# A change to a kernel

A Trainium2 kernel in raw Bass. Each change is traced through the code before it is run; then its result is given, and at the end why.

## The inputs

From the reference program:

~~~python
D_MODEL = 1024
BATCH = 1
SEQ = 512
DEPTH = 2
DEC_BATCH = 8
DEC_SEQ = 16
PAST_LEN = 256
CHUNK = 64
Q_BLOCK = 128
N_EVEN = (DEPTH + 1) // 2
N_ODD = DEPTH // 2
ALPHA = (2 * DEPTH) ** 0.25
BETA = (8 * DEPTH) ** -0.25
EPS = 1e-5
NEG_INF = -1e30
MLA_HEADS = 8
Q_LORA = 256
KV_LORA = 128
MLA_NOPE_DIM = 64
MLA_ROPE_DIM = 32
MLA_QK_DIM = MLA_NOPE_DIM + MLA_ROPE_DIM
MLA_V_DIM = 64
MLA_ROPE_THETA = 10000.0
MLA_W = MLA_HEADS * MLA_V_DIM
DIFF_HEADS = 4
DIFF_HD = 64
DIFF_ROT = DIFF_HD // 4
ROPE_THETA = 500000.0
DIFF_W = DIFF_HEADS * 2 * DIFF_HD
SB_HEADS = 16
SB_HD = 64
SB_W = SB_HEADS * SB_HD
EVEN_SECTIONS = (Q_LORA, KV_LORA, MLA_ROPE_DIM, MLA_W, DIFF_W, DIFF_W, DIFF_W, DIFF_W)
EVEN_IN = Q_LORA + KV_LORA + MLA_ROPE_DIM + MLA_W + 4 * DIFF_W
EVEN_OUT = MLA_W + DIFF_W
DV_START = Q_LORA + KV_LORA + MLA_ROPE_DIM + MLA_W + 2 * DIFF_W
kernel_name = 'hybrid_stream_mla_diff_stickbreak_step'
~~~

The reference program's inputs, by name, type and shape:

~~~text
x_prompt: float32 [1, 512, 1024]
x_sample: float32 [8, 16, 1024]
cache_mla_ckv: float32 [1, 8, 256, 128]
cache_mla_krope: float32 [1, 8, 256, 32]
cache_diff_k: float32 [1, 8, 256, 4, 2, 64]
cache_diff_v: float32 [1, 8, 256, 4, 128]
cache_sb_k: float32 [1, 8, 256, 16, 64]
cache_sb_v: float32 [1, 8, 256, 16, 64]
w_in_even: float32 [1, 1024, 2976]
q_norm_g: float32 [1, 256]
w_uq: float32 [1, 256, 768]
kv_norm_g: float32 [1, 128]
w_uk: float32 [1, 128, 8, 64]
w_uv: float32 [1, 128, 8, 64]
diff_lambda_q: float32 [1, 2, 64]
diff_lambda_k: float32 [1, 2, 64]
diff_subln_g: float32 [1, 128]
w_out_even: float32 [1, 1024, 1024]
ln_even_g: float32 [1, 1024]
ln_even_b: float32 [1, 1024]
w_in_odd: float32 [1, 1024, 4096]
w_out_odd: float32 [1, 1024, 1024]
ln_odd_g: float32 [1, 1024]
ln_odd_b: float32 [1, 1024]
~~~

## The kernel

This version passes the check below. Parts that the changes do not touch are left out, as marked.

~~~python
from contextlib import ExitStack
import math
import numpy as np
import concourse.bass as bass
from concourse import mybir
F32 = mybir.dt.float32
BF16 = mybir.dt.bfloat16
ALU = mybir.AluOpType
ACT = mybir.ActivationFunctionType
AX_X = mybir.AxisListType.X
P = 128
D = 1024
KD = D // P
SEQ, STREAMS, NEW, PAST = 512, 8, 16, 256
PT_TILES = SEQ // P
TILES = PT_TILES + 1
S_TILE = PT_TILES
TOK = TILES * P
CKV_SLOTS = 2
STAGES = 3
F32R = mybir.dt.float32r
MASKS = 2 * P + NEW
SMALL = 13
ALPHA = 4 ** 0.25
EPS = 1e-5
MH, NOPE, ROT, MV = 8, 64, 32, 64
QK = NOPE + ROT
QL, KVL = 256, 128
SEC_A = QL + KVL + ROT
DH, HD, DROT = 4, 64, 16
MLA_W = MH * MV
DIFF_W = DH * 2 * HD
LAM_INIT = 0.8 - 0.6 * math.exp(-0.3 * 0)
MLA_SCALE = QK ** -0.5
HEAD_SCALE = HD ** -0.5
GROUPS, GH = 4, 4
GW = GH * HD
DIFF_ROWS = DH * 2 * NEW
QUAD = 2 * NEW
def pipeline(steps, fillers, place, after=None, ahead=None):
    jobs, done, later = [], 0, {}
    turns = len(steps) + 3
    def between(i, here):
        nonlocal done
        if place != here:
            return []
        want = len(fillers) * (i + 1) // turns
        out = [job for bundle in fillers[done:want] for job in bundle]
        done = want
        return later.pop(i, []) + out if place == "end" else out + later.pop(i, [])
    for job in (ahead(steps[0]) if ahead else []):
# ... lines 52 to 73 left out
COST = {"k": 2.9, "v": 2.9, "q": 3.5, "g": 3.5, "out": 2.8, "kT": 0.25, "xT": 0.5}
def cost(bundle):
    return sum(COST.get(job[0], 0.0) for job in bundle)
def share(bundles, room):
    total, out, i, spent = sum(map(cost, bundles)), [], 0, 0.0
    for k in range(len(room)):
        want, turn = total * sum(room[:k + 1]) / sum(room), []
        while i < len(bundles) and (k == len(room) - 1 or spent + cost(bundles[i]) / 2 <= want):
            spent += cost(bundles[i])
            turn.append(bundles[i])
            i += 1
        out.append(turn)
    return out
ROOM = {"3": 0.8, "0": 1.3, "S": 1.0, "2": 0.8, "1": 1.1}
def stick_pipeline(steps, fills, after):
    jobs, later = [], {}
    samples = [j for j, s in enumerate(steps) if s[0] == "BS"]
    for i in range(len(steps) + 3):
        now = steps[i] if i < len(steps) else None
        fill = fills[i] if i < len(fills) else []
        if now and (i == 0 or now[1] != steps[i - 1][1]):
            jobs.append(("gblocks", now[1]))
        if now:
            jobs.append(("score", now))
        for bundle in fill[:1]:
            jobs += bundle
        if 2 <= i < len(steps) + 2:
            s = steps[i - 2]
            jobs.append(("turn", s))
            if s[0] == "B":
                jobs.append(("turn2", s))
        for bundle in fill[1:]:
            jobs += bundle
        for j in samples:
            if i == max([j - 2, 0] + [k for k in samples if k < j]):
                jobs += [("cacheT",) + steps[j] + (k,) for k in range(2)]
        jobs += later.pop(i, [])
        if i >= 3:
            s = steps[i - 3]
            jobs.append(("value", s))
            for turns_on, job in after(s):
                later.setdefault(i + turns_on, []).append(job)
        if 1 <= i <= len(steps):
            jobs.append(("weigh", steps[i - 1]))
        if now:
            jobs.append(("stick", now))
    for i in sorted(later):
        jobs += later[i]
    return jobs
def mingle(prompt, samples):
    n = len(prompt) // len(samples)
    return [s for i, one in enumerate(samples) for s in prompt[i * n:(i + 1) * n] + [one]]
HALF = 256
QUARTERS = 4
SECTIONS = [name + i for name in ("A", "G", "dk", "dv", "dq", "gd", "out00", "out01") for i in "01"]
# ... lines 129 to 131 left out
def convert(*sections):
    return [("cvt", QUARTERS * SECTIONS.index(s) + k) for s in sections for k in range(QUARTERS)]
def beside(bundles, conversions):
    n = len(bundles)
    return [b + conversions[len(conversions) * i // n:len(conversions) * (i + 1) // n] for i, b in enumerate(bundles)]
def flat_jobs(bundles):
    return [job for bundle in bundles for job in bundle]
COMPLETE = (1, 2, 3)
def out_blocks(job):
    _, layer, part, t, _ = job
    if part == 0:
        return range(0, 4)
    if layer == 0 or t in COMPLETE:
        return range(4, 8)
    return range(4, 6) if part == 1 else range(6, 8)
def last_part(layer, t):
    return 1 if layer == 0 or t in COMPLETE else 2
def make_schedule():
    tiles = range(TILES)
    jobs = [("xT", 0, t, h) for t in tiles for h in range(2)] + convert("A0", "A1")
# ... lines 152 to 164 left out
    fill = [[("clear",), ("dk", 0)]]
# ... lines 166 to 171 left out
    steps = mingle([("M", t, h) for t in range(PT_TILES) for h in range(MH)], [("MS", b) for b in range(STREAMS)])
    jobs += pipeline(steps, fill, "end", ahead=lambda s: [("cacheT",) + s] if s[0] == "MS" else [])
    jobs += [("dqT", S_TILE), ("dqT", 0), ("om",), ("qblocks",)]
    fill = []
# ... lines 176 to 179 left out
    steps = mingle([("D", t, h) for t in range(PT_TILES) for h in range(DH)], [("DS", b) for b in range(STREAMS)])
# ... lines 181 to 183 left out
        after=lambda s: [(1, ("dsT", s[1]))] if s[0] == "DS" else [(1, ("post", s[1]))] if s[2] == DH - 1 else [])
# ... lines 185 to 189 left out
    jobs += [("out", 0, 0, t, 0) for t in tiles[2:]]
    jobs += flat_jobs(beside([[("out", 0, 0, t, 1)] for t in tiles[2:]], convert("out010")))
    jobs += flat_jobs(beside([[("out", 0, 1, t, 0)] for t in tiles[:2]], convert("out011")))
    for t in tiles:
        if t > 1:
            jobs += [("out", 0, 1, t, 0)]
        if t == S_TILE:
            jobs += convert("k0")
        jobs += [("out", 0, 1, t, 1), ("ln", 0, t)] + ([("shift", 0, t - 1)] if t else [])
        if t > 2:
            jobs += [("xT", 1, t - 3, 0), ("xT", 1, t - 3, 1)]
    jobs += [("shift", 0, S_TILE)]
    def project(g):
        if g:
            keys = [[("k", g, 0)]] + [[("k", g, t), ("kT", g, t - 1)] for t in tiles[1:]]
        else:
            keys = [[("k", g, 0), ("xT", 1, 2, 0), ("xT", 1, 2, 1)], [("k", g, 1), ("kT", g, 0), ("xT", 1, 3, 0), ("xT", 1, 3, 1)],
                    [("k", g, 2), ("kT", g, 1)], [("k", g, 3), ("kT", g, 2)]]
        fill = beside(keys, convert(f"v{g}"))
        values = [[("v", g, t)] for t in tiles]
        if g:
            values[0] += [("kT", g, S_TILE)]
            fill += beside(values, convert(f"q{g}"))
        else:
            fill += values[:2] + [[("kT", g, 3), ("xT", 1, S_TILE, 0), ("xT", 1, S_TILE, 1), ("k", g, S_TILE)]]
            values[2] += [("kT", g, S_TILE)]
            fill += beside(values[2:], convert(f"q{g}"))
        fill += beside([[("q", g, blk, part)] for blk in range(2) for part in range(2)], convert(f"g{g}"))
        gates = [[("g", g, 0, 0)], [("g", g, 0, 1), ("sig", g, 0)], [("g", g, 1, 0), ("silu", g, 0)], [("g", g, 1, 1), ("sig", g, 1)]]
        return fill + beside(gates, convert(f"k{g + 1}" if g + 1 < GROUPS else "out100")) + [[("silu", g, 1)]]
    jobs += flat_jobs(project(0))
    steps, fills, last = [], [], (GROUPS - 1, STREAMS // 2 - 1)
    for g in range(GROUPS):
        if g + 1 < GROUPS:
            order = [(3, 0), (0, 0), (2, 0), (1, 0), (3, 1), (0, 1), (2, 1), (1, 1)]
            steps += mingle([("B", g, t, blk) for t, blk in order], [("BS", g, p) for p in range(STREAMS // 2)])
            fills += share(project(g + 1), [ROOM[s] for s in ("3", "0", "S", "2", "1", "S", "3", "0", "S", "2", "1", "S")])
        else:
            for p, t in enumerate((3, 2, 1, 0)):
                steps += [("BS", g, p), ("B", g, t, 0), ("B", g, t, 1)]
            fill = [[("ocvt", 0), ("ocvt", 1)], [("ocvt", 2), ("ocvt", 3)]]
            fill += beside([[("out", 1, 0, t, 0)] for t in tiles], convert("out101"))
            fill += beside([[("out", 1, 0, t, 1)] for t in tiles], convert("out110") + [("ocvt", 4), ("ocvt", 5)])
            fill += beside([[("out", 1, 1, t, 0)] for t in (S_TILE, 3)], convert("out111"))
            fill += [[("out", 1, 1, 3, 1), ("ln", 1, 3)], [("out", 1, 1, S_TILE, 1)], [("shift", 1, 3), ("out", 1, 1, 2, 0)]]
            fill += [[("out", 1, 1, 2, 1), ("ln", 1, 2)], [("out", 1, 1, 0, 0)], [("shift", 1, 2), ("out", 1, 1, 0, 1)]]
            fill += [[("out", 1, 1, 1, 0)], [("out", 1, 1, 1, 1), ("ln", 1, 1), ("shift", 1, 1)]]
            fills += share(fill, [1.0] * 15)
    jobs += stick_pipeline(
        steps, fills,
        lambda s: [(1, ("bsT", s[1], s[2]))] + ([(2, ("otile", S_TILE))] if s[1:] == last else []) if s[0] == "BS"
        else [(1, ("otile", s[2]))] if s[1] == GROUPS - 1 and s[3] == 1 else [])
    for t in (S_TILE, 0):
        jobs += [("out", 1, 2, t, 0), ("out", 1, 2, t, 1), ("ln", 1, t)]
    jobs += [("shift", 1, S_TILE), ("shift", 1, 0)]
    return jobs
SLOTS = {"pair0": (0, 1), "pair1": (2, 3), "turn0": (4,), "turn1": (5,), "value0": (6,), "proj0": (7,),
         "score0": (0,), "score1": (1,), "turn2": (2,), "proj1": (3,)}
SHARED = ("turn0", "turn1", "value0", "proj0")
PLAIN = {"score": ("score0", "score1"), "other": SHARED + ("proj1", "turn2")}
PAIRED = {"score": ("pair0", "pair1"), "other": SHARED}
RING_OF = {k: "score" for k in ("score", "score2")}
# ... lines 252 to 254 left out
def sections_of(job):
    kind = job[0]
    if kind in ("A", "G", "dv"):
        return [f"{kind}{job[2]}"]
    if kind in ("dk", "dq", "gd"):
        return [kind + "0", kind + "1"]
    if kind in ("k", "v", "q", "g"):
        return [f"{kind}{job[1]}"]
    if kind == "out":
        return [f"out{job[1]}{min(job[2], 1)}{job[4]}"]
    return []
def assign_banks(schedule):
    pairs = [i for i, j in enumerate(schedule) if j[0] == "score" and j[1][0] in ("B", "BS")]
    uses, turns, holder, where = {s: 0 for s in SLOTS}, {}, {}, {}
    for i, job in enumerate(schedule):
        ring = RING_OF.get(job[0])
        if ring:
            slots = (PAIRED if pairs[0] <= i <= pairs[-1] else PLAIN)[ring]
            n = turns.get(slots, 0)
            turns[slots] = n + 1
            slot = slots[n % len(slots)]
# ... lines 276 to 281 left out
def turn_blocks(step):
    if step[0] in ("M", "D"):
        return [(j * P, P) for j in range(step[1] + 1)]
    if step[0] == "B":
        return [(j * P, P) for j in range(step[2] + 1)]
    return [(0, P), (P, P), (PAST, NEW)]
def width(step):
    a, n = turn_blocks(step)[-1]
    return a + n
def trunk_kernel(nc, a, out):
    schedule = make_schedule()
    where = assign_banks(schedule)
    steps = [j[1] for j in schedule if j[0] == "score"]
# ... lines 295 to 298 left out
    def sem(name):
        return ctx.enter_context(nc.semaphore(name))
    def alloc(stack, name, shape, dt=F32):
        return stack.enter_context(nc.sbuf_tensor(name, [P] + shape, dt))
    with ctx:
        def sb(name, shape, dt=F32):
            return alloc(ctx, name, shape, dt)
        x_sb = sb("x_sb", [TILES, D])
# ... lines 307 to 321 left out
        stats = sb("stats", [2, 8])
        stats2 = sb("stats2", [2, 8])
        coef = sb("coef", [2, 8])
        bn = sb("bn", [2, 6])
        mv = sb("mv", [2, 2])
        rstd = sb("rstd", [2, 1])
        minus_half = sb("minus_half", [10])
# ... lines 329 to 331 left out
        gates = alloc(l0, "gates", [TILES, MLA_W])
# ... lines 333 to 372 left out
        gains = [lat_flat[:, 0:D], lat_flat[:, D:2 * D]]
# ... lines 374 to 378 left out
        l1 = ExitStack()
        v_n = alloc(l1, "v_n", [2, TILES, GW])
        k_n = alloc(l1, "k_n", [2, GW])
        kT = alloc(l1, "kT", [2, 2, TOK])
        qT1 = alloc(l1, "qT1", [2, 2, TOK])
        gT = alloc(l1, "gT", [2, 2, TOK])
        probs1 = alloc(l1, "probs1", [3, 2, 512])
        oT = alloc(l1, "oT", [KD, TOK])
        qblk1 = alloc(l1, "qblk1", [STREAMS, 2, QUAD])
        k_c = alloc(l1, "k_c", [2, 2, GW])
        v_c = alloc(l1, "v_c", [2, 2, GW])
        k_cT = alloc(l1, "k_cT", [2, 2, PAST])
        wT1 = flat(work8).rearrange("p (s a n) -> p s a n", s=2, a=2)
        gtmp = flat(probs)[:, 0:TOK]
        newv1 = flat(probs)[:, 1024:1536].rearrange("p (a n) -> p a n", a=2)
        gains1 = [kT[:, 0, :, :].rearrange("p a b -> p (a b)")[:, 0:D], v_n[:, 0, :, :].rearrange("p a b -> p (a b)")[:, 0:D]]
        l1.close()
        pair = [ctx.enter_context(nc.psum_tensor(f"pair{i}", [P, 2, 512], F32)) for i in range(2)]
        bank = {b: ctx.enter_context(nc.psum_tensor(b, [P, 512], F32)) for b in ("turn0", "turn1", "value0", "proj0")}
# ... lines 398 to 404 left out
        gains_in, gains1_in = sem("gains_in"), sem("gains1_in")
# ... lines 406 to 408 left out
        ocvt_hi, ocvt_done = sem("ocvt_hi"), sem("ocvt_done")
# ... lines 410 to 422 left out
        gate_e, gate_m, gate_s, gates_done = sem("gate_e"), sem("gate_m"), sem("gate_s"), sem("gates_done")
        pow_in, pow_out = sem("pow_in"), sem("pow_out")
        post_done, ln_done = sem("post_done"), sem("ln_done")
        scale_done, norm_done, gained = sem("scale_done"), sem("norm_done"), sem("gained")
        dve_step, act_step, pool_step = sem("dve_step"), sem("act_step"), sem("pool_step")
        stored = sem("stored")
        stored_ckv, stored_dv = sem("stored_ckv"), sem("stored_dv")
# ... lines 430 to 433 left out
        def ps(job):
            return bank[where[job][0]]
        def score_view(job):
            s = job[1]
            return ps(job)[:, :, 0:width(s)] if s[0] == "B" else ps(job)[:, 0, 0:width(s)]
        def stick_view(s):
            p = probs1[:, nth[s] % 3, :, 0:width(s)]
            return p if s[0] == "B" else p[:, 0, :]
        def wait_filled(eng, job):
            eng.wait_ge(filled[where[job][0]], where[job][1])
        def wait_drained(eng, job):
            eng.wait_ge(drained[where[job][0]], where[job][1])
        def wait_bank(eng, job):
            for b, n in where[job][2]:
                eng.wait_ge(drained[b], n)
        def tok(t):
            return slice(t * P, (t + 1) * P)
        def new(b):
            return slice(SEQ + b * NEW, SEQ + (b + 1) * NEW)
        def ordinal(kinds, pick=lambda j: True):
            js = [j for j in schedule if j[0] in kinds and pick(j)]
            return {j: i + 1 for i, j in enumerate(js)}
        pow_no = ordinal(("rms", "post", "ln"))
        rot_no = ordinal(("dq", "dk"))
        ln_no = ordinal(("ln",))
        gate_no = ordinal(("sig",))
        two_parts_no = ordinal(("xT", "ogT"))
        ocvt_no = ordinal(("ocvt", "otile"))
        kn_no = ordinal(("k",))
# ... lines 463 to 486 left out
        y_p = out[0].rearrange("b (t p) d -> t p (b d)", p=P)
        y_s = out[1].rearrange("b q d -> (b q) d")
# ... lines 489 to 502 left out
        def _(sp):
            C_Q, C_G = SEC_A + MLA_W, SEC_A
# ... lines 505 to 542 left out
            def load_diff_k(b):
                sp.dma_start(dk_c[:, b % 2, :, :], dk_cache[:, b, :, :]).then_inc(dk_in[b % 2], 16)
            def load_diff_v(b):
                sp.dma_start(dv_c[:, b % 2, :, :], dv_cache[:, b, :, :]).then_inc(dv_in[b % 2], 16)
            def load_diff_new(b):
                sp.dma_start(newv[0:NEW, :], dv_s[b * NEW:(b + 1) * NEW, :]).then_inc(newv_in, 16)
            def load_latent_new(b):
                sp.dma_start(newckv[0:NEW, b % 2, :], ckv_s[b * NEW:(b + 1) * NEW, :]).then_inc(newckv_in[b % 2], 16)
            def load_stick_k(g, b):
                sp.dma_start(k_c[:, b % 2, :, :], sk_cache[:, b, :, g * GW:(g + 1) * GW]).then_inc(kc_in[b % 2], 16)
            def load_stick_v(g, b):
                sp.dma_start(v_c[:, b % 2, :, :], sv_cache[:, b, :, g * GW:(g + 1) * GW]).then_inc(vc_in[b % 2], 16)
                if b == 0:
                    sp.wait_ge(stored_v[g], 16)
                sp.dma_start(newv1[0:NEW, b % 2, :],
                             sv_s[b * NEW:(b + 1) * NEW, g * GW:(g + 1) * GW]).then_inc(vc_in[b % 2], 16)
# ... lines 559 to 561 left out
            def reload_x(tiles_):
                for t in tiles_:
                    src = x_p[:, t, :] if t < PT_TILES else x_s
                    sp.dma_start(x_sb[:, t, :], src).then_inc(xres_in[t], 16)
            for job in schedule:
# ... lines 567 to 619 left out
                            wait_filled(sp, job)
                            for b in (2 * pair, 2 * pair + 1):
                                (load_stick_k if kind == "cacheT" else load_stick_v)(g, b)
                if job == ("ocvt", 5):
                    wait_filled(sp, last_value[GROUPS - 2])
                    wait_filled(sp, last_samples_before)
                    sp.wait_ge(stored_vn[0], 16 * PT_TILES * GROUPS // 2)
                    sp.wait_ge(stored_v[GROUPS - 2], 16)
                    for i, name in enumerate(("ln_odd_g", "ln_odd_b")):
                        sp.dma_start(gains1[i], a[name].rearrange("a c -> (a c)").partition_broadcast(P)).then_inc(gains1_in, 16)
        @block.gpsimd
        def _(pool):
            nc.gpsimd.memset(minus_half[:, :], -0.5).then_inc(pool_step, 1)
            pool.wait_ge(pool_step, 1)
            total = 0
            for job in schedule:
# ... lines 636 to 659 left out
                elif kind == "post":
                    pool.wait_ge(pow_in, pow_no[job])
                    nc.gpsimd.tensor_tensor(ss[:, 2, 0:DH], ss[:, 1, 0:DH], minus_half[:, 0:DH], ALU.pow).then_inc(pow_out, 1)
                elif kind == "ln":
                    i = ln_no[job] % 2
                    pool.wait_ge(pow_in, pow_no[job])
                    nc.gpsimd.tensor_tensor(rstd[:, i, :], mv[:, i, 1:2], minus_half[:, 0:1], ALU.pow).then_inc(pow_out, 1)
                elif kind == "shift":
                    _, layer, t = job
                    n = ln_no[("ln", layer, t)]
                    pool.wait_ge(gained, n)
                    pool.wait_ge(gains_in if layer == 0 else gains1_in, 32)
                    x_ = x_sb[:, t, :]
                    nc.gpsimd.tensor_tensor(x_, x_, (gains if layer == 0 else gains1)[1], ALU.add).then_inc(ln_done, 1)
                    if layer == 1:
                        pool.wait_ge(ln_done, n)
                        total += 16
                        pool.dma_start(y_p[t] if t < PT_TILES else y_s, x_sb[:, t, :]).then_inc(stored, 16)
                elif kind in ("k", "v"):
                    _, g, t = job
                    wait_drained(pool, job)
# ... lines 681 to 699 left out
        def _(pe):
            def mm(o, l, r, first, last):
                return nc.tensor.matmul(o, l, r, start=first, stop=last)
            def product(o, sta, mov, first, last):
                (s_hi, s_lo), (m_hi, m_lo) = sta, mov
                mm(o, s_hi, m_hi, first, False)
                mm(o, s_hi, m_lo, False, False)
                return mm(o, s_lo, m_hi, False, last)
            def x_block(k, cols):
                return xT_hi[:, k, cols], xT_lo[:, k, cols]
            def w_block(sec, c0, n):
                slot = SECTIONS.index(sec) % 2
                return w_hi[:, slot, c0:c0 + n], w_lo[:, slot, c0:c0 + n]
            def wait_quarter(job, sec, quarter):
                if units[sec][0] == job:
                    pe.wait_ge(cvt_done, QUARTERS * SECTIONS.index(sec) + quarter + 1)
            def project(job, t):
                wait_bank(pe, job)
                for i, sec in enumerate(sections_of(job)):
                    n = SEC_A - HALF if sec == "A1" else HALF
                    for k in range(KD):
                        wait_quarter(job, sec, k // 2)
                        m = product(ps(job)[:, i * HALF:i * HALF + n], x_block(k, tok(t)), w_block(sec, k * HALF, n),
                                    k == 0, k == KD - 1)
                m.then_inc(filled[where[job][0]], 1)
            def transposes(job, pieces):
                wait_bank(pe, job)
                for c0, src in pieces:
                    r, c = src.shape
                    i = nc.tensor.transpose(ps(job)[0:c, c0:c0 + r], src, ident[0:r, 0:r])
                i.then_inc(filled[where[job][0]], 1)
            pe.wait_ge(consts_in, 16)
            for job in schedule:
# ... lines 733 to 809 left out
                elif kind in ("score", "score2"):
# ... lines 811 to 864 left out
                    else:
                        _, g, pair = s
                        o = o[:, 0, :]
                        wait_drained(pe, ("kT", g, S_TILE))
                        pe.wait_ge(blocks_done, blocks_no[("gblocks", g)])
                        for i in range(2):
                            wait_drained(pe, ("cacheT",) + s + (i,))
                        quads = [(2 * pair + i, blk, slice((2 * i + blk) * QUAD, (2 * i + blk + 1) * QUAD))
                                 for i in range(2) for blk in range(2)]
                        for b, blk, r in quads:
                            mm(o[r, 0:PAST], qblk1[:, b, blk, :], k_cT[:, b % 2, blk, :], True, True)
                        for b, blk, r in quads:
                            mm(o[r, PAST:n], qblk1[:, b, blk, :], kT[:, g % 2, blk, new(b)], True, False)
                        for b, blk, r in quads:
                            m = mm(o[r, PAST:n], identb[:, r], mask_new[:, :], False, True)
                        m.then_inc(done, 1)
# ... lines 881 to 982 left out
                elif kind == "out":
                    _, layer, part, t, h = job
                    if layer == 0:
                        wait_drained(pe, ("ogT", t, part))
                    else:
                        pe.wait_ge(ocvt_done, ocvt_no[("ocvt", 4 * part + 3 if part == 0 else 5)])
                        if part == last_part(layer, t):
                            pe.wait_ge(ocvt_done, ocvt_no[("otile", t)])
                    wait_bank(pe, job)
                    sec = sections_of(job)[0]
                    ks = out_blocks(job)
                    for k in ks:
                        wait_quarter(job, sec, k % 4)
                        m = product(ps(job)[:, :], x_block(k, tok(t)), w_block(sec, k % 4 * 512, 512), k == ks[0], k == ks[-1])
                    m.then_inc(done, 1)
                elif kind in ("k", "v"):
# ... lines 999 to 1015 left out
        def transposed(job):
            h, t = (job[3], job[2]) if job[0] == "xT" else (job[2], job[1])
            ks = slice(4 * h, 4 * h + 4)
            return (lambda buf: buf[:, ks, tok(t)]), ps(job)[:, :].rearrange("p (k n) -> p k n", k=4)
        def words_of(n):
            if SECTIONS[n // QUARTERS] != "A1":
                return lambda buf: buf
            return lambda buf: buf.rearrange("p (k c) -> p k c", k=2)[:, :, 0:SEC_A - HALF]
        def heads_of(job):
            if job[0] == "otile":
                return slice(2 * GROUPS - 2, 2 * GROUPS), tok(job[1])
            return slice(job[1], job[1] + 1), slice(0, TOK)
        def wait_heads(eng, job):
            wait_filled(eng, units[f"g{GROUPS - 1}"][1])
            g = GROUPS - 1 if job[0] == "otile" else job[1] // 2
            if job[0] == "ocvt":
                wait_drained(eng, last_value[g])
            elif job[1] < S_TILE:
                wait_drained(eng, ("value", ("B", g, job[1], 1)))
            if job[0] == "ocvt" or job[1] == S_TILE:
                wait_drained(eng, ("bsT", g, STREAMS // 2 - 1))
        @block.scalar
        def _(act):
            steps_done = [0]
            def link(ins):
                steps_done[0] += 1
                ins.then_inc(act_step, 1)
                act.wait_ge(act_step, steps_done[0])
            for job in schedule:
# ... lines 1045 to 1058 left out
                elif kind in ("ocvt", "otile"):
# ... lines 1060 to 1196 left out
                elif kind == "sig":
# ... lines 1198 to 1203 left out
                    link(nc.scalar.activation(gtmp, gtmp, ACT.Exp, scale=-1.0))
                    nc.scalar.activation(gtmp, gtmp, ACT.Ln, bias=1.0).then_inc(gate_e, 1)
                elif kind == "silu":
                    n = gate_no[("sig",) + job[1:]]
                    act.wait_ge(gate_m, n)
                    nc.scalar.activation(gtmp, gtmp, ACT.Exp).then_inc(gate_s, 1)
                elif kind == "shift":
                    n = ln_no[("ln",) + job[1:]]
                    x_, i = x_sb[:, job[2], :], n % 2
                    act.wait_ge(scale_done, n)
                    nc.scalar.activation(x_, x_, ACT.Identity, bias=mv[:, i, 0:1], scale=rstd[:, i, :]).then_inc(norm_done, 1)
        @block.vector
        def _(dve):
            v = nc.vector
            steps_done = [0]
            def link(ins):
                steps_done[0] += 1
                ins.then_inc(dve_step, 1)
                dve.wait_ge(dve_step, steps_done[0])
            def rotate(x1, x2, cos, sin, t1, t2):
                v.tensor_tensor(t1, x1, sin, ALU.mult)
                link(v.tensor_tensor(t2, x2, sin, ALU.mult))
                v.tensor_tensor(x1, x1, cos, ALU.mult)
                link(v.tensor_tensor(x2, x2, cos, ALU.mult))
                link(v.tensor_tensor(x1, x1, t2, ALU.subtract))
                return v.tensor_tensor(x2, x2, t1, ALU.add)
            v.memset(kr_c[:, 0:2 * ROT], 0.0).then_inc(setup_done, 1)
            for job in schedule:
# ... lines 1232 to 1244 left out
                elif kind in ("ocvt", "otile"):
# ... lines 1246 to 1358 left out
                    v.tensor_tensor(e, z, e, ALU.subtract).then_inc(drained[where[("score", s)][0]], 1)
# ... lines 1360 to 1457 left out
                elif kind == "out":
                    _, layer, part, t, h = job
                    x_ = x_sb[:, t, h * 512:(h + 1) * 512]
                    if part == 0:
# ... lines 1462 to 1464 left out
                        v.scalar_tensor_tensor(out=x_, in0=x_, scalar=ALPHA, in1=ps(job)[:, :], op0=ALU.mult,
                                               op1=ALU.add).then_inc(done, 1)
                    else:
                        wait_drained(dve, ("out", layer, part - 1, t, h))
                        wait_filled(dve, job)
                        v.tensor_tensor(x_, x_, ps(job)[:, :], ALU.add).then_inc(done, 1)
                elif kind == "ln":
                    _, layer, t = job
                    x_, i = x_sb[:, t, :], ln_no[job] % 2
                    for h in range(2):
                        wait_drained(dve, ("out", layer, last_part(layer, t), t, h))
                    v.bn_stats(bn[:, 0, :], x_[:, 0:512])
                    link(v.bn_stats(bn[:, 1, :], x_[:, 512:]))
                    link(v.bn_aggr(mv[:, i, :], bn[:, :, :]))
                    v.tensor_scalar(mv[:, i, 1:2], mv[:, i, 1:2], EPS, None, ALU.add).then_inc(pow_in, 1)
                elif kind == "shift":
                    _, layer, t = job
                    x_, n = x_sb[:, t, :], ln_no[("ln", layer, t)]
                    dve.wait_ge(pow_out, pow_no[("ln", layer, t)])
                    v.scalar_tensor_tensor(out=mv[:, n % 2, 0:1], in0=mv[:, n % 2, 0:1], scalar=-1.0, in1=rstd[:, n % 2, :],
                                           op0=ALU.mult, op1=ALU.mult).then_inc(scale_done, 1)
                    dve.wait_ge(gains_in if layer == 0 else gains1_in, 32)
                    dve.wait_ge(norm_done, n)
                    v.tensor_tensor(x_, x_, (gains if layer == 0 else gains1)[0], ALU.mult).then_inc(gained, 1)
                elif kind == "kT":
                    _, g, t = job
                    wait_filled(dve, job)
                    v.tensor_copy(kT[:, g % 2, :, tok(t)], ps(job)[:, 0:2 * P].rearrange("p (k n) -> p k n", k=2)).then_inc(done, 1)
                elif kind == "gblocks":
                    g = job[1]
                    if g == 0:
                        link(v.memset(qblk1[:, :, :, :], 0.0))
                    for blk in range(2):
                        wait_drained(dve, ("q", g, blk, 1))
                    for par in range(2):
                        r = slice(HD * par, HD * par + HD)
                        ins = v.tensor_copy(qblk1[r, :, :, par * NEW:(par + 1) * NEW],
                                            qT1[r, g % 2, :, tok(S_TILE)].rearrange("p k (b q) -> p b k q", b=STREAMS))
                    ins.then_inc(blocks_done, 1)
                elif kind == "sig":
                    _, g, blk = job
# ... lines 1506 to 1513 left out
_INS = ['x_prompt', 'x_sample', 'cache_mla_ckv', 'cache_mla_krope', 'cache_diff_k', 'cache_diff_v', 'cache_sb_k',
# ... lines 1515 to 1517 left out
_OUTS = [(1, SEQ, D), (STREAMS, NEW, D), (1, 1, SEQ, KVL), (1, 1, SEQ, ROT), (1, 1, SEQ, DH, 2, HD),
# ... lines 1519 to 1529 left out
    second = r // NEW % 2
    sign = np.stack([1 - second, second], 1).astype(np.float32)
    pos = np.concatenate([np.arange(SEQ), PAST + r % NEW]).astype(np.float32)
    def rope(rot, theta):
        half = rot // 2
        inv = np.exp(np.float32(-math.log(theta)) * np.arange(half, dtype=np.float32) * np.float32(2.0 / rot))
        ang = pos[:, None] * inv[None, :].astype(np.float32)
        both = np.concatenate([np.cos(ang), np.sin(ang)], 1).astype(np.float32)
        return np.ascontiguousarray(both.reshape(TILES, P, rot).transpose(1, 0, 2))
    return {"c_ident": np.eye(P, dtype=np.float32), "c_masks": masks, "c_sel": sel, "c_sign": sign,
            "c_ropem": rope(ROT, 10000.0), "c_roped": rope(DROT, 500000.0)}
def kernel(**inputs):
# ... lines 1542 to 1545 left out
    for name, x in list((n, inputs[n]) for n in _INS) + list(shape_constants().items()):
        x = np.ascontiguousarray(x)
        arrays[f"in_{name}_dram"] = x
        aps[name] = nc.dram_tensor(f"in_{name}_dram", x.shape, mybir.dt.from_np(x.dtype), kind="ExternalInput").ap()
    outs = [nc.dram_tensor(f"out_{i}_dram", shape, F32, kind="ExternalOutput").ap() for i, shape in enumerate(_OUTS)]
# ... lines 1551 to 1554 left out
~~~

## The check

Each version is built for the chip and then run in the instruction-level simulator with its race detector on. The run must end, and the outputs must be finite and agree with the reference within bounds. A version can fail by a data race, a semaphore race, a deadlock, NaN or inf, wrong values, a read of memory that it has not written, or a refusal by the build. The simulator fills memory that was never written with NaN and refuses most reads of bytes that still belong to an earlier tile.

## Change 1, to the kernel above

~~~diff
--- before.py
+++ after.py
@@ -88,16 +88,12 @@
 def stick_pipeline(steps, fills, after):
     jobs, later = [], {}
     samples = [j for j, s in enumerate(steps) if s[0] == "BS"]
-    for i in range(len(steps) + 3):
-        now = steps[i] if i < len(steps) else None
-        fill = fills[i] if i < len(fills) else []
-        if now and (i == 0 or now[1] != steps[i - 1][1]):
-            jobs.append(("gblocks", now[1]))
-        if now:
-            jobs.append(("score", now))
+    for i, now in enumerate(steps):
+        fill = fills[i]
+        jobs.append(("score", now))
         for bundle in fill[:1]:
             jobs += bundle
-        if 2 <= i < len(steps) + 2:
+        if i >= 2:
             s = steps[i - 2]
             jobs.append(("turn", s))
             if s[0] == "B":
@@ -113,12 +109,9 @@
             jobs.append(("value", s))
             for turns_on, job in after(s):
                 later.setdefault(i + turns_on, []).append(job)
-        if 1 <= i <= len(steps):
+        if i >= 1:
             jobs.append(("weigh", steps[i - 1]))
-        if now:
-            jobs.append(("stick", now))
-    for i in sorted(later):
-        jobs += later[i]
+        jobs.append(("stick", now))
     return jobs
 def mingle(prompt, samples):
     n = len(prompt) // len(samples)
@@ -136,7 +129,7 @@
     return [b + conversions[len(conversions) * i // n:len(conversions) * (i + 1) // n] for i, b in enumerate(bundles)]
 def flat_jobs(bundles):
     return [job for bundle in bundles for job in bundle]
-COMPLETE = (1, 2, 3)
+COMPLETE = (1, 2, 3, S_TILE)
 def out_blocks(job):
     _, layer, part, t, _ = job
     if part == 0:
@@ -190,20 +183,17 @@
     jobs += [("out", 0, 0, t, 0) for t in tiles[2:]]
     jobs += flat_jobs(beside([[("out", 0, 0, t, 1)] for t in tiles[2:]], convert("out010")))
     jobs += flat_jobs(beside([[("out", 0, 1, t, 0)] for t in tiles[:2]], convert("out011")))
-    for t in tiles:
-        if t > 1:
-            jobs += [("out", 0, 1, t, 0)]
-        if t == S_TILE:
-            jobs += convert("k0")
-        jobs += [("out", 0, 1, t, 1), ("ln", 0, t)] + ([("shift", 0, t - 1)] if t else [])
-        if t > 2:
-            jobs += [("xT", 1, t - 3, 0), ("xT", 1, t - 3, 1)]
-    jobs += [("shift", 0, S_TILE)]
+    def finish(t):
+        return [("out", 0, 1, t, 1), ("ln", 0, t), ("shift", 0, t)]
+    def layer1(t):
+        return [("xT", 1, t, 0), ("xT", 1, t, 1)]
+    jobs += finish(0) + [("out", 0, 1, 2, 0)] + finish(1) + layer1(0) + [("out", 0, 1, 3, 0), ("out", 0, 1, S_TILE, 0)] + layer1(1)
+    jobs += finish(2) + convert("k0")[:2] + finish(3) + convert("k0")[2:] + layer1(2) + finish(S_TILE)
     def project(g):
         if g:
             keys = [[("k", g, 0)]] + [[("k", g, t), ("kT", g, t - 1)] for t in tiles[1:]]
         else:
-            keys = [[("k", g, 0), ("xT", 1, 2, 0), ("xT", 1, 2, 1)], [("k", g, 1), ("kT", g, 0), ("xT", 1, 3, 0), ("xT", 1, 3, 1)],
+            keys = [[("k", g, 0)] + layer1(3), [("k", g, 1), ("kT", g, 0)],
                     [("k", g, 2), ("kT", g, 1)], [("k", g, 3), ("kT", g, 2)]]
         fill = beside(keys, convert(f"v{g}"))
         values = [[("v", g, t)] for t in tiles]
@@ -211,11 +201,13 @@
             values[0] += [("kT", g, S_TILE)]
             fill += beside(values, convert(f"q{g}"))
         else:
-            fill += values[:2] + [[("kT", g, 3), ("xT", 1, S_TILE, 0), ("xT", 1, S_TILE, 1), ("k", g, S_TILE)]]
+            fill += values[:2] + [[("kT", g, 3)] + layer1(S_TILE) + [("k", g, S_TILE)]]
             values[2] += [("kT", g, S_TILE)]
             fill += beside(values[2:], convert(f"q{g}"))
-        fill += beside([[("q", g, blk, part)] for blk in range(2) for part in range(2)], convert(f"g{g}"))
+        fill += beside([[("q", g, blk, part)] for blk in range(2) for part in range(2)], convert(f"g{g}")) + [[("gblocks", g)]]
         gates = [[("g", g, 0, 0)], [("g", g, 0, 1), ("sig", g, 0)], [("g", g, 1, 0), ("silu", g, 0)], [("g", g, 1, 1), ("sig", g, 1)]]
+        if g + 1 == GROUPS:
+            gates[3][1:1] = [("ocvt", k) for k in range(4)]
         return fill + beside(gates, convert(f"k{g + 1}" if g + 1 < GROUPS else "out100")) + [[("silu", g, 1)]]
     jobs += flat_jobs(project(0))
     steps, fills, last = [], [], (GROUPS - 1, STREAMS // 2 - 1)
@@ -225,23 +217,25 @@
             steps += mingle([("B", g, t, blk) for t, blk in order], [("BS", g, p) for p in range(STREAMS // 2)])
             fills += share(project(g + 1), [ROOM[s] for s in ("3", "0", "S", "2", "1", "S", "3", "0", "S", "2", "1", "S")])
         else:
-            for p, t in enumerate((3, 2, 1, 0)):
-                steps += [("BS", g, p), ("B", g, t, 0), ("B", g, t, 1)]
-            fill = [[("ocvt", 0), ("ocvt", 1)], [("ocvt", 2), ("ocvt", 3)]]
-            fill += beside([[("out", 1, 0, t, 0)] for t in tiles], convert("out101"))
-            fill += beside([[("out", 1, 0, t, 1)] for t in tiles], convert("out110") + [("ocvt", 4), ("ocvt", 5)])
-            fill += beside([[("out", 1, 1, t, 0)] for t in (S_TILE, 3)], convert("out111"))
-            fill += [[("out", 1, 1, 3, 1), ("ln", 1, 3)], [("out", 1, 1, S_TILE, 1)], [("shift", 1, 3), ("out", 1, 1, 2, 0)]]
-            fill += [[("out", 1, 1, 2, 1), ("ln", 1, 2)], [("out", 1, 1, 0, 0)], [("shift", 1, 2), ("out", 1, 1, 0, 1)]]
-            fill += [[("out", 1, 1, 1, 0)], [("out", 1, 1, 1, 1), ("ln", 1, 1), ("shift", 1, 1)]]
-            fills += share(fill, [1.0] * 15)
+            order = [(3, 0), 0, (3, 1), 1, (2, 0), 2, (2, 1), 3, (1, 0), (1, 1), (0, 0), (0, 1)]
+            steps += [("BS", g, s) if s in range(STREAMS // 2) else ("B", g) + s for s in order]
+            outs = iter(beside([[("out", 1, 0, t, 0)] for t in (3, 2, 1, 0, S_TILE)], convert("out101"))
+                        + beside([[("out", 1, 0, t, 1)] for t in (3, 2, 1, 0, S_TILE)], convert("out110"))
+                        + beside([[("out", 1, 1, t, 0)] for t in (3, 0)], convert("out111")))
+            fill = [[next(outs) for _ in range(n)] for n in (1, 1, 2, 1, 2, 1, 2, 1, 1)]
+            fill[5].append([("ocvt", 4), ("ocvt", 5)])
+            fills += fill + [[[("out", 1, 1, 3, 1), ("ln", 1, 3)]], [[("shift", 1, 3), ("out", 1, 1, 0, 1)]],
+                             [[("out", 1, 1, 2, 0)], [("out", 1, 1, 2, 1), ("ln", 1, 2)]]]
     jobs += stick_pipeline(
         steps, fills,
-        lambda s: [(1, ("bsT", s[1], s[2]))] + ([(2, ("otile", S_TILE))] if s[1:] == last else []) if s[0] == "BS"
+        lambda s: [(1, ("bsT", s[1], s[2]))] + ([(1, ("otile", S_TILE))] if s[1:] == last else []) if s[0] == "BS"
         else [(1, ("otile", s[2]))] if s[1] == GROUPS - 1 and s[3] == 1 else [])
-    for t in (S_TILE, 0):
-        jobs += [("out", 1, 2, t, 0), ("out", 1, 2, t, 1), ("ln", 1, t)]
-    jobs += [("shift", 1, S_TILE), ("shift", 1, 0)]
+    before, first, second = ("B", GROUPS - 1, 1, 1), ("B", GROUPS - 1, 0, 0), ("B", GROUPS - 1, 0, 1)
+    jobs += [("turn", first), ("turn2", first), ("value", before), ("weigh", second), ("otile", 1)]
+    jobs += [("shift", 1, 2), ("out", 1, 1, S_TILE, 0), ("turn", second), ("turn2", second), ("value", first)]
+    jobs += [("out", 1, 1, S_TILE, 1), ("value", second), ("otile", 0), ("ln", 1, S_TILE)]
+    jobs += [("out", 1, 1, 1, 0), ("shift", 1, S_TILE), ("out", 1, 1, 1, 1), ("ln", 1, 1)]
+    jobs += [("out", 1, 2, 0, 0), ("shift", 1, 1), ("out", 1, 2, 0, 1), ("ln", 1, 0), ("shift", 1, 0)]
     return jobs
 SLOTS = {"pair0": (0, 1), "pair1": (2, 3), "turn0": (4,), "turn1": (5,), "value0": (6,), "proj0": (7,),
          "score0": (0,), "score1": (1,), "turn2": (2,), "proj1": (3,)}
@@ -269,7 +263,7 @@
     for i, job in enumerate(schedule):
         ring = RING_OF.get(job[0])
         if ring:
-            slots = (PAIRED if pairs[0] <= i <= pairs[-1] else PLAIN)[ring]
+            slots = (PAIRED if i >= pairs[0] else PLAIN)[ring]
             n = turns.get(slots, 0)
             turns[slots] = n + 1
             slot = slots[n % len(slots)]
@@ -322,7 +316,7 @@
         stats = sb("stats", [2, 8])
         stats2 = sb("stats2", [2, 8])
         coef = sb("coef", [2, 8])
-        bn = sb("bn", [2, 6])
+        bn = sb("bn", [TILES, 12])
         mv = sb("mv", [2, 2])
         rstd = sb("rstd", [2, 1])
         minus_half = sb("minus_half", [10])
@@ -384,13 +378,15 @@
         gT = alloc(l1, "gT", [2, 2, TOK])
         probs1 = alloc(l1, "probs1", [3, 2, 512])
         oT = alloc(l1, "oT", [KD, TOK])
-        qblk1 = alloc(l1, "qblk1", [STREAMS, 2, QUAD])
+        qblk1 = alloc(l1, "qblk1", [2, STREAMS * 2 * QUAD])
         k_c = alloc(l1, "k_c", [2, 2, GW])
         v_c = alloc(l1, "v_c", [2, 2, GW])
         k_cT = alloc(l1, "k_cT", [2, 2, PAST])
         wT1 = flat(work8).rearrange("p (s a n) -> p s a n", s=2, a=2)
         gtmp = flat(probs)[:, 0:TOK]
         newv1 = flat(probs)[:, 1024:1536].rearrange("p (a n) -> p a n", a=2)
+        def q_blocks(g):
+            return qblk1[:, g % 2, :].rearrange("p (b k c) -> p b k c", b=STREAMS, k=2)
         gains1 = [kT[:, 0, :, :].rearrange("p a b -> p (a b)")[:, 0:D], v_n[:, 0, :, :].rearrange("p a b -> p (a b)")[:, 0:D]]
         l1.close()
         pair = [ctx.enter_context(nc.psum_tensor(f"pair{i}", [P, 2, 512], F32)) for i in range(2)]
@@ -423,7 +419,8 @@
         gate_e, gate_m, gate_s, gates_done = sem("gate_e"), sem("gate_m"), sem("gate_s"), sem("gates_done")
         pow_in, pow_out = sem("pow_in"), sem("pow_out")
         post_done, ln_done = sem("post_done"), sem("ln_done")
-        scale_done, norm_done, gained = sem("scale_done"), sem("norm_done"), sem("gained")
+        stats_done, gained = sem("stats_done"), sem("gained")
+        stored_y = sem("stored_y")
         dve_step, act_step, pool_step = sem("dve_step"), sem("act_step"), sem("pool_step")
         stored = sem("stored")
         stored_ckv, stored_dv = sem("stored_ckv"), sem("stored_dv")
@@ -456,6 +453,7 @@
         pow_no = ordinal(("rms", "post", "ln"))
         rot_no = ordinal(("dq", "dk"))
         ln_no = ordinal(("ln",))
+        stats_no = ordinal(("out",), lambda j: j[2] == last_part(j[1], j[3]))
         gate_no = ordinal(("sig",))
         two_parts_no = ordinal(("xT", "ogT"))
         ocvt_no = ordinal(("ocvt", "otile"))
@@ -620,6 +618,17 @@
                             wait_filled(sp, job)
                             for b in (2 * pair, 2 * pair + 1):
                                 (load_stick_k if kind == "cacheT" else load_stick_v)(g, b)
+                if kind == "shift" and job[1] == 1:
+                    t, n = job[2], ln_no[("ln",) + job[1:]]
+                    y = y_p[t] if t < PT_TILES else y_s
+                    if n < len(ln_no):
+                        sp.wait_ge(ln_done, n)
+                        sp.dma_start(y, x_sb[:, t, :]).then_inc(stored_y, 16)
+                    else:
+                        for h in range(2):
+                            cols = slice(h * 512, (h + 1) * 512)
+                            sp.wait_ge(ln_done, n + h)
+                            sp.dma_start(y[:, cols], x_sb[:, t, cols]).then_inc(stored_y, 16)
                 if job == ("ocvt", 5):
                     wait_filled(sp, last_value[GROUPS - 2])
                     wait_filled(sp, last_samples_before)
@@ -627,6 +636,7 @@
                     sp.wait_ge(stored_v[GROUPS - 2], 16)
                     for i, name in enumerate(("ln_odd_g", "ln_odd_b")):
                         sp.dma_start(gains1[i], a[name].rearrange("a c -> (a c)").partition_broadcast(P)).then_inc(gains1_in, 16)
+            sp.wait_ge(stored_y, 16 * (TILES + 1))
         @block.gpsimd
         def _(pool):
             nc.gpsimd.memset(minus_half[:, :], -0.5).then_inc(pool_step, 1)
@@ -663,18 +673,10 @@
                 elif kind == "ln":
                     i = ln_no[job] % 2
                     pool.wait_ge(pow_in, pow_no[job])
+                    if ln_no[job] > 2:
+                        n = ln_no[job] - 2
+                        pool.wait_ge(ln_done, n)
                     nc.gpsimd.tensor_tensor(rstd[:, i, :], mv[:, i, 1:2], minus_half[:, 0:1], ALU.pow).then_inc(pow_out, 1)
-                elif kind == "shift":
-                    _, layer, t = job
-                    n = ln_no[("ln", layer, t)]
-                    pool.wait_ge(gained, n)
-                    pool.wait_ge(gains_in if layer == 0 else gains1_in, 32)
-                    x_ = x_sb[:, t, :]
-                    nc.gpsimd.tensor_tensor(x_, x_, (gains if layer == 0 else gains1)[1], ALU.add).then_inc(ln_done, 1)
-                    if layer == 1:
-                        pool.wait_ge(ln_done, n)
-                        total += 16
-                        pool.dma_start(y_p[t] if t < PT_TILES else y_s, x_sb[:, t, :]).then_inc(stored, 16)
                 elif kind in ("k", "v"):
                     _, g, t = job
                     wait_drained(pool, job)
@@ -872,9 +874,9 @@
                         quads = [(2 * pair + i, blk, slice((2 * i + blk) * QUAD, (2 * i + blk + 1) * QUAD))
                                  for i in range(2) for blk in range(2)]
                         for b, blk, r in quads:
-                            mm(o[r, 0:PAST], qblk1[:, b, blk, :], k_cT[:, b % 2, blk, :], True, True)
+                            mm(o[r, 0:PAST], q_blocks(g)[:, b, blk, :], k_cT[:, b % 2, blk, :], True, True)
                         for b, blk, r in quads:
-                            mm(o[r, PAST:n], qblk1[:, b, blk, :], kT[:, g % 2, blk, new(b)], True, False)
+                            mm(o[r, PAST:n], q_blocks(g)[:, b, blk, :], kT[:, g % 2, blk, new(b)], True, False)
                         for b, blk, r in quads:
                             m = mm(o[r, PAST:n], identb[:, r], mask_new[:, :], False, True)
                         m.then_inc(done, 1)
@@ -985,13 +987,17 @@
                     if layer == 0:
                         wait_drained(pe, ("ogT", t, part))
                     else:
-                        pe.wait_ge(ocvt_done, ocvt_no[("ocvt", 4 * part + 3 if part == 0 else 5)])
+                        if part == 1:
+                            for k in (4, 5):
+                                pe.wait_ge(ocvt_done, ocvt_no[("ocvt", k)])
                         if part == last_part(layer, t):
                             pe.wait_ge(ocvt_done, ocvt_no[("otile", t)])
                     wait_bank(pe, job)
                     sec = sections_of(job)[0]
                     ks = out_blocks(job)
                     for k in ks:
+                        if layer == 1 and part == 0:
+                            pe.wait_ge(ocvt_done, ocvt_no[("ocvt", k)])
                         wait_quarter(job, sec, k % 4)
                         m = product(ps(job)[:, :], x_block(k, tok(t)), w_block(sec, k % 4 * 512, 512), k == ks[0], k == ks[-1])
                     m.then_inc(done, 1)
@@ -1207,11 +1213,6 @@
                     n = gate_no[("sig",) + job[1:]]
                     act.wait_ge(gate_m, n)
                     nc.scalar.activation(gtmp, gtmp, ACT.Exp).then_inc(gate_s, 1)
-                elif kind == "shift":
-                    n = ln_no[("ln",) + job[1:]]
-                    x_, i = x_sb[:, job[2], :], n % 2
-                    act.wait_ge(scale_done, n)
-                    nc.scalar.activation(x_, x_, ACT.Identity, bias=mv[:, i, 0:1], scale=rstd[:, i, :]).then_inc(norm_done, 1)
         @block.vector
         def _(dve):
             v = nc.vector
@@ -1468,24 +1469,32 @@
                         wait_drained(dve, ("out", layer, part - 1, t, h))
                         wait_filled(dve, job)
                         v.tensor_tensor(x_, x_, ps(job)[:, :], ALU.add).then_inc(done, 1)
+                    if part == last_part(layer, t):
+                        wait_drained(dve, job)
+                        v.bn_stats(bn[:, t, 6 * h:6 * h + 6], x_).then_inc(stats_done, 1)
                 elif kind == "ln":
                     _, layer, t = job
                     x_, i = x_sb[:, t, :], ln_no[job] % 2
                     for h in range(2):
                         wait_drained(dve, ("out", layer, last_part(layer, t), t, h))
-                    v.bn_stats(bn[:, 0, :], x_[:, 0:512])
-                    link(v.bn_stats(bn[:, 1, :], x_[:, 512:]))
-                    link(v.bn_aggr(mv[:, i, :], bn[:, :, :]))
+                    dve.wait_ge(stats_done, max(stats_no["out", layer, last_part(layer, t), t, h] for h in range(2)))
+                    link(v.bn_aggr(mv[:, i, :], bn[:, t, :].rearrange("p (a b) -> p a b", a=2)))
                     v.tensor_scalar(mv[:, i, 1:2], mv[:, i, 1:2], EPS, None, ALU.add).then_inc(pow_in, 1)
+                    dve.wait_ge(gains_in if layer == 0 else gains1_in, 32)
+                    v.scalar_tensor_tensor(out=x_, in0=x_, scalar=mv[:, i, 0:1], in1=(gains if layer == 0 else gains1)[0],
+                                           op0=ALU.subtract, op1=ALU.mult).then_inc(gained, 1)
                 elif kind == "shift":
                     _, layer, t = job
-                    x_, n = x_sb[:, t, :], ln_no[("ln", layer, t)]
+                    n = ln_no[("ln", layer, t)]
+                    dve.wait_ge(gained, n)
                     dve.wait_ge(pow_out, pow_no[("ln", layer, t)])
-                    v.scalar_tensor_tensor(out=mv[:, n % 2, 0:1], in0=mv[:, n % 2, 0:1], scalar=-1.0, in1=rstd[:, n % 2, :],
-                                           op0=ALU.mult, op1=ALU.mult).then_inc(scale_done, 1)
-                    dve.wait_ge(gains_in if layer == 0 else gains1_in, 32)
-                    dve.wait_ge(norm_done, n)
-                    v.tensor_tensor(x_, x_, (gains if layer == 0 else gains1)[0], ALU.mult).then_inc(gained, 1)
+                    halves = 2 if n == len(ln_no) else 1
+                    for h in range(halves):
+                        cols = slice(h * 512, D if halves == 1 else (h + 1) * 512)
+                        x_ = x_sb[:, t, cols]
+                        v.scalar_tensor_tensor(out=x_, in0=x_, scalar=rstd[:, n % 2, :],
+                                               in1=(gains if layer == 0 else gains1)[1][:, cols],
+                                               op0=ALU.mult, op1=ALU.add).then_inc(ln_done, 1)
                 elif kind == "kT":
                     _, g, t = job
                     wait_filled(dve, job)
@@ -1493,12 +1502,12 @@
                 elif kind == "gblocks":
                     g = job[1]
                     if g == 0:
-                        link(v.memset(qblk1[:, :, :, :], 0.0))
+                        link(v.memset(qblk1[:, :, :], 0.0))
                     for blk in range(2):
                         wait_drained(dve, ("q", g, blk, 1))
                     for par in range(2):
                         r = slice(HD * par, HD * par + HD)
-                        ins = v.tensor_copy(qblk1[r, :, :, par * NEW:(par + 1) * NEW],
+                        ins = v.tensor_copy(q_blocks(g)[r, :, :, par * NEW:(par + 1) * NEW],
                                             qT1[r, g % 2, :, tok(S_TILE)].rearrange("p k (b q) -> p b k q", b=STREAMS))
                     ins.then_inc(blocks_done, 1)
                 elif kind == "sig":
~~~

### Trace

1. Hunks in order.
- `stick_pipeline`: runs only over real steps, drops the `gblocks` job and the three drain turns.
- `COMPLETE` gains `S_TILE`, which alters `out_blocks` and `last_part`.
- Layer-0 end: `finish`/`layer1` reorder out, ln, shift, xT and k0 conversions.
- `project`: `gblocks` moves into it; ocvt 0..3 move behind `("g", 3, 1, 1)`.
- Last group: new step order, fills and a hand-written tail.
- `assign_banks`: PAIRED from the first pair onward.
- `bn` becomes [5,12]; `qblk1` becomes [2,512], so `k_c`, `v_c` and `k_cT` shift by 2 KiB.
- Semaphores: `scale_done`/`norm_done` out, `stats_done`/`stored_y` in.
- SP takes over the y stores; Pool and ACT lose shift; Pool ln gains a `ln_done` wait.
- PE: `q_blocks(g)`, and per-k ocvt waits. DVE: bn_stats in out, new ln and shift arithmetic, gblocks views.

2. Last group's counts. `order` has 12 steps, indices 36..47: (3,0)=36, BS0=37, (3,1)=38, BS1=39, (2,0)=40, BS2=41, (2,1)=42, BS3=43, (1,0)=44, (1,1)=45, (0,0)=46, (0,1)=47. `outs` has 5+5+2=12 bundles and the counts 1,1,2,1,2,1,2,1,1 sum to 12. Nine fills plus three is 12, so `fills[i]` exists for all 48 steps.

3. Does each out follow its inputs? The `out(1,0,·,0)` bundles fill f0..f3, `out(1,0,·,1)` f4..f6, and `out(1,1,3,0)`, `out(1,1,0,0)` are f7, f8 (i=43, 44).
- ocvt 4,5 sit in f5 (i=41). They need value 35 (at i=38) and bsT(2,3) (at i=39): earlier.
- otile 3 follows value 38 (i=41), so it lands at i=42, ahead of i=43. otile 2 follows value 42 (i=45), lands at 46, and out(1,1,2) is at 47.
- BS3=43 has its value at 46; bsT and otile S share the list for 47 in that order, before out(1,1,S) in the tail.
- Tile 0 is not in COMPLETE: part 1 covers blocks 4,5, then part 2 covers 6,7 after otile 0. Every tile gets blocks 0..7 exactly once.

4. Is the tail complete? After i=47: turn 45, turn2 45, value 44, weigh 46 and stick 47 are issued. Left are turn 46, turn2 46, turn 47, turn2 47, values 45, 46, 47, weigh 47. The tail has exactly these, weigh(47) before turn(47). With two `wT1` slots, turn 46 follows value 44 and turn 47 follows value 45. otile 1 follows value 45 and otile 0 follows value 47. Nothing remains in `later` beyond 47.

5. ocvt 0..3 write xT blocks that project(3) reads. `wait_heads` has `wait_filled(eng, units[f"g{GROUPS - 1}"][1])`, the job just before them, and the Trainium skill's tensor engine page says matmuls complete in program order, so earlier xT readers are done. Their heads are groups 0 and 1; the last group-1 value falls at step 3 of group 2. PE then waits `ocvt_no[("ocvt", k)]` per block. Closed, with no cycle.

6. gblocks. The memset at g=0 covers both slots, `qblk1[:, :, :]`. Could gblocks(2) overwrite slot 0 under group 0 scores? It waits for q(2) drained; q(2) is issued on PE inside group 1, after all group-0 scores, so they have completed. The copies hit the same columns every time, so the zeros stand. The view is 8*2*32=512, matching the buffer. PE waits `blocks_no[("gblocks", g)]`.

7. Layer-0 reorder. The last out010 user is `("out", 0, 1, S_TILE, 0)`, placed before `convert("k0")[:2]`. The last out011 user is in finish(S), ahead of v0's conversion. Each out(0,1,t,·) appears once per tile: h=0 for 0,1 earlier, 2, 3, S here. xT(1,t) follows finish(t), and tiles 3 and S are transposed before their k jobs. Layer-0 ln and shift order stays 0,1,2,3,S.

8. Statistics. After the last-part add, `wait_drained(dve, job)` makes the half visible to bn_stats, which writes `bn[:, t, 6h:6h+6]`. ln waits for the larger `stats_no` of the two halves; increments come from DVE in that order. This orders bn_aggr's read and also the overwrite of `x_` after the bn_stats reads. bn_aggr is linked before both readers of mv. The tensor_scalar writes column 1 while the next operation reads column 0: no overlap.

9. mv and rstd have two slots. Every schedule place has shift(n-1) before ln(n) (layer 1: 3, 2, S, 1, 0). Before ln n rewrites `mv[i]`, shift n-2 has waited `pow_out`, so Pool's read is over, and `gained`, so DVE's scalar read is over. Pool's write of `rstd[i]` waits `ln_done` n-2, which DVE raises in shift n-2, earlier in its stream. Ordered, and free of a cycle.

10. Arithmetic: (x-mean)*gamma, then *rstd+beta, is the layer norm. All operands are fp32 in SBUF starting at partition 0 with equal widths; `[P, 1]` scalars are legal on VectorE. The gains wait moved from shift into ln; gains1 is loaded at `("ocvt", 5)` (i=41), before ln(1,3) at i=45. The SP line that loads the layer-0 gains is left out, so its place cannot be checked.

11. Output. `len(ln_no)`=10. Layer-1 tiles have n=6..10. For n=10 (tile 0) DVE raises `ln_done` to 10 and 11, and SP waits 10 then 11. Stores: 4 + 2 = 6 times 16 = 96 = `16 * (TILES + 1)`. Pool's `total` loses its share together with the matching `stored` increments. SP blocks at shift(1,3), but gains1 was issued earlier, and no printed later load feeds that DVE work.

12. Banks: PAIRED after the last pair leaves scores on the pair slots and other jobs on SHARED. The ring code is partly omitted; `wait_bank` carries drains. In the tail every drain's engine work comes from that job or earlier ones, so no circular wait shows.

13. Space: `qblk1` adds 2 KiB and `bn` 192 bytes; the total cannot be formed. The shifted `k_c`, `v_c`, `k_cT` overlay layer-0 buffers that are partly unseen, with first loads gated by omitted lines. That is the remaining uncertainty, not a shown fault.

14. Weighing: no printed line leaves a fault. The riskiest new access is the in-place `x_` overwrite in ln, closed by the `stats_done` wait; next is the `qblk1` rewrite, closed by the q drain. The forecast is a pass, with the shifted overlay as the main doubt.

Verdict before the run: it passes the check (chance of passing: 75 in 100).

### Result

The version passed the check. It also gave the right result on a Trainium2 chip.

## Why change 1 passed

A near version deadlocked:

~~~text
DeadlockException: Deadlock detected!
simulate(): machine quiescent with 15 timeline(s) still parked — deadlock:
  Core 0: DVE waits for an instruction of its own.
  Core 0: DVE is stuck at I-12166 (BNStats, kernel.py:1478): pow_in (Sem171) is 8 and must be >= 9. DVE I-12182 (TensorScalarPtr, kernel.py:1486) would add 1, but comes 9 instructions after this wait, on the same en
~~~

From that version to this one:

~~~diff
--- before.py
+++ after.py
@@ -317,5 +317,5 @@
         stats2 = sb("stats2", [2, 8])
         coef = sb("coef", [2, 8])
-        bn = sb("bn", [2, 12])
+        bn = sb("bn", [TILES, 12])
         mv = sb("mv", [2, 2])
         rstd = sb("rstd", [2, 1])
@@ -454,5 +454,4 @@
         rot_no = ordinal(("dq", "dk"))
         ln_no = ordinal(("ln",))
-        ln_jobs = list(ln_no)
         stats_no = ordinal(("out",), lambda j: j[2] == last_part(j[1], j[3]))
         gate_no = ordinal(("sig",))
@@ -1472,9 +1471,6 @@
                         v.tensor_tensor(x_, x_, ps(job)[:, :], ALU.add).then_inc(done, 1)
                     if part == last_part(layer, t):
-                        n = ln_no[("ln", layer, t)]
                         wait_drained(dve, job)
-                        if n > 2:
-                            dve.wait_ge(pow_in, pow_no[ln_jobs[n - 3]])
-                        v.bn_stats(bn[:, n % 2, 6 * h:6 * h + 6], x_).then_inc(stats_done, 1)
+                        v.bn_stats(bn[:, t, 6 * h:6 * h + 6], x_).then_inc(stats_done, 1)
                 elif kind == "ln":
                     _, layer, t = job
@@ -1483,5 +1479,5 @@
                         wait_drained(dve, ("out", layer, last_part(layer, t), t, h))
                     dve.wait_ge(stats_done, max(stats_no["out", layer, last_part(layer, t), t, h] for h in range(2)))
-                    link(v.bn_aggr(mv[:, i, :], bn[:, i, :].rearrange("p (a b) -> p a b", a=2)))
+                    link(v.bn_aggr(mv[:, i, :], bn[:, t, :].rearrange("p (a b) -> p a b", a=2)))
                     v.tensor_scalar(mv[:, i, 1:2], mv[:, i, 1:2], EPS, None, ALU.add).then_inc(pow_in, 1)
                     dve.wait_ge(gains_in if layer == 0 else gains1_in, 32)
~~~

The easiest place to break was the early `bn_stats` that each last-part `out` job now issues. In layer 0 the order is `finish(1)`, `layer1(0)`, `("out", 0, 1, 3, 0)`, `("out", 0, 1, S_TILE, 0)`, `layer1(1)`, `finish(2)`. Tile S therefore writes statistics before tile 2's `ln`, which is third.

The near version had two rows, `bn[:, n % 2, ...]`. Tile S is `ln` number 5 and shared its row with number 3, tile 2. It guarded the reuse with `dve.wait_ge(pow_in, pow_no[ln_jobs[n - 3]])`, so DVE waited for tile 2's `ln`, which DVE itself issues later. The message shows that shape: I-12166 (BNStats) needs `pow_in` 9 and has 8, and I-12182, which would add 1, comes 9 instructions later. That the pair is tiles S and 2 is likely: the message names no tile, and the rms count is not printed.

The rule is that a VectorE queue is strict FIFO (the Trainium skill's PSUM page), so a wait cannot be met by a later instruction on it; the message says the same.

In this version `bn` has `TILES` rows and `bn[:, t, 6 * h:6 * h + 6]` gives each tile its own. No wait is needed: a row is reused only in layer 1, after `link(v.bn_aggr(...))` in `("ln", 0, t)` has finished reading it.

The trace in hindsight. The forecast was right. Step 8 came closest: it quoted `bn[:, t, 6h:6h+6]` and showed the add, the statistics and the aggregate ordered by `wait_drained`, `stats_done` and `link`. It did not ask when a row is reused, or that tile S's statistics precede tile 2's `ln`, so the pass was reached without the point that the near version broke. Recounted: 12 fills, 10 `ln` jobs, 96 for `stored_y`, 192 bytes more for `bn`. 

Steps 10, 12 and 13 rested partly on left-out lines: the layer-0 gains load, the ring code and the overlaid buffers. The pass settles these three doubts for the simulator, and the stated chip run gave the right result.

To carry over. When per-tile work moves ahead of the job that consumes it and shares a few slots, list that engine's jobs in order and check that any slot-reuse wait is met by an instruction issued earlier there; one slot per tile avoids that wait here.
